# A change to a kernel

A Trainium2 kernel in raw Bass. Each change is traced through the code before it is run; then its result is given, and at the end why.

## The inputs

From the reference program:

~~~python
D_MODEL = 2048
BATCH = 1
SEQ = 512
DEPTH = 2
CHUNK = 64
HEAD_DIM = 64
D_MIX = D_MODEL
A_HEADS = (D_MIX // 2) // HEAD_DIM
A_WIDTH = A_HEADS * HEAD_DIM
A_LEFT_CHUNKS = 8
A_BAND = (A_LEFT_CHUNKS + 1) * CHUNK
MAX_REL_DIST = 128
B_HEADS = (D_MIX - A_WIDTH) // HEAD_DIM
B_WIDTH = B_HEADS * HEAD_DIM
B_KV_HEADS = max(1, B_HEADS // 8)
B_KV_WIDTH = B_KV_HEADS * HEAD_DIM
B_WINDOW = 128
B_BAND_CHUNKS = max(1, B_WINDOW // CHUNK)
B_BAND = B_BAND_CHUNKS * CHUNK
ROPE_THETA = 10000.0
EPS = 1e-6
NEG = -1e30
COL_SIZES = [A_WIDTH, A_WIDTH, A_WIDTH, A_WIDTH, B_WIDTH, B_KV_WIDTH, B_KV_WIDTH, B_WIDTH]
D_IN = sum(COL_SIZES)
SPLITS = [int(v) for v in np.cumsum(COL_SIZES)[:-1]]
kernel_name = "hybrid_chunked_relbias_swa_sink_gated"
_drawn_inputs = setup_inputs
def setup_inputs(seed: int = 0) -> dict:
    key = jax.random.key(seed)
    ks = jax.random.split(key, 8)
    x = jax.random.normal(ks[0], (BATCH, SEQ, D_MODEL), jnp.float32)
    norm_g = 1.0 + 0.02 * jax.random.normal(ks[1], (DEPTH, D_MODEL), jnp.float32)
    w_in = jax.random.normal(ks[2], (DEPTH, D_MODEL, D_IN), jnp.float32) * (D_MODEL ** -0.5)
    a_rel_bias = 0.1 * jax.random.normal(ks[3], (DEPTH, A_HEADS, 2 * MAX_REL_DIST + 1), jnp.float32)
    b_sinks = 0.5 * jax.random.normal(ks[4], (DEPTH, B_HEADS), jnp.float32)
    w_out = jax.random.normal(ks[5], (DEPTH, D_MIX, D_MODEL), jnp.float32) * (D_MIX ** -0.5)
    final_norm_g = 1.0 + 0.02 * jax.random.normal(ks[6], (D_MODEL,), jnp.float32)
    return {"x": x, "norm_g": norm_g, "w_in": w_in, "a_rel_bias": a_rel_bias,
            "b_sinks": b_sinks, "w_out": w_out, "final_norm_g": final_norm_g}
def setup_inputs(seed=0):
    import zlib
    import numpy as np
    out = dict(_drawn_inputs(seed))
    spreads = {}
    factors = {'norm_g': 8.0, 'a_rel_bias': 8.0, 'b_sinks': 8.0, 'final_norm_g': 2.79}
    for name, (base, spread) in spreads.items():
        noise = np.random.default_rng([zlib.crc32(name.encode()), seed]).standard_normal(out[name].shape)
        drawn = base * np.exp(spread * noise) if base else spread * noise
        out[name] = __import__('jax').numpy.asarray(drawn.astype(out[name].dtype))
    for name, factor in factors.items():
        out[name] = (out[name] * factor).astype(out[name].dtype)
    return out
~~~

## The kernel

This version passes the check below. Parts that the changes do not touch are left out, as marked.

~~~python
from contextlib import ExitStack
import numpy as np
import concourse.bass as bass
from concourse import mybir
F32 = mybir.dt.float32
F32R = mybir.dt.float32r
ALU = mybir.AluOpType
ACT = mybir.ActivationFunctionType
P = 128
SEQ = 512
D_MODEL = 2048
DEPTH = 2
# ... lines 13 to 25 left out
PAIRS = A_WIDTH // P
PTS = 4
# ... lines 28 to 37 left out
V_LAYER = PAIRS + 1
ROPES = PAIRS + 1
# ... lines 40 to 42 left out
SUM_END = (OUT_TILES // 2, OUT_TILES // 2 - 1)
SUM_K = 5
CHUNKS = (("s", 0), ("s", 1), ("s", 2), ("s", 3), ("s", 4), ("p", 0), ("p", 1), ("p", 2))
BLOCKS = 7 * P
PLAIN = 4 * P
N_PLAIN = KT // 2 - SUM_K
SUM_PLACES = 3
SUM_TURNS = tuple(len(range(p, SUM_K, SUM_PLACES)) for p in range(SUM_PLACES))
PLAIN_FIRST = (SUM_PLACES * BLOCKS, SUM_PLACES * BLOCKS + PLAIN, SUM_PLACES * BLOCKS - PLAIN)
W11, W12, S3, W22, S1, S2, S4 = range(7)
# ... lines 53 to 59 stand in the diff
IN_FIRST = (0, PLAIN, PLAIN + BLOCKS, PLAIN + 2 * BLOCKS, PLAIN + 3 * BLOCKS)
IN_TURNS = (1, 2, 2, 2, 1)
HI_AHEAD = 3
LO_AHEAD = 2
# ... lines 64 to 69 stand in the diff
PV_A = (8, 14)
HALF_OUT_AT = (8, 14)
SUM_HALVES_AT = (12, 15)
TANH_AT, TURN_V_AT, GATE_AT = 3, 4, 5
HI_Q_AT, LO_Q_AT, HI_K_AT, LO_K_AT = 11, 12, 12, 13
SCORES_B = (2, 5, 8, 11, 15, 18, 21, 24, 28, 31, 34, 37, 41, 44, 47, 50)
TURN_AT = 3
VALUES_AT = 5
TILES_B = (("q", 2), ("q", 3), ("g", 0), ("q", 4), ("q", 5), ("g", 1), ("q", 6), ("q", 7),
           ("g", 2), ("g", 3), ("g", 4), ("g", 5), ("g", 6), ("g", 7))
# ... lines 80 to 92 left out
def trunk(nc, xT, w, rb, sinks, gains, cos, sin, eye, flip, ext, xs, ys, out):
    with ExitStack() as ctx:
# ... lines 95 to 98 left out
        def sem(name):
            return ctx.enter_context(nc.semaphore(name))
# ... lines 101 to 113 left out
        k_st = sb("k_st", [P, 2, 2, SEQ], F32R)
# ... lines 115 to 151 left out
        k_hi2, k_lo2 = k_st[:, 0, :, :], k_st[:, 1, :, :]
# ... lines 153 to 179 left out
        h_sum_lo = sem("h_sum_lo")
# ... lines 181 to 194 left out
        nsink_set = sem("nsink_set")
        acc_done = [sem("acc_done0"), sem("acc_done1")]
        ms_done = sem("ms_done")
        sqrt_done = sem("sqrt_done")
        root_done = sem("root_done")
        spread_done = sem("spread_done")
        rstd_done = sem("rstd_done")
        tanh_done = sem("tanh_done")
        gate_done = sem("gate_done")
        q_hi_done = sem("q_hi_done")
# ... lines 205 to 210 stand in the diff
        v_turned = sem("v_turned")
        v_hi_done = sem("v_hi_done")
        v_done = sem("v_done")
        strips_in = sem("strips_in")
        s_done = sem("s_done")
        biased = sem("biased")
        low_biased = sem("low_biased")
        exp_done = sem("exp_done")
        den_done = sem("den_done")
        rden_done = sem("rden_done")
# ... lines 221 to 256 left out
        def pair_a(L, a):
            return L * (2 * PAIRS) + a
# ... lines 259 to 278 left out
        def chunk(c):
            return slice(c * KC * P, (c + 1) * KC * P)
        def att_a(L, a):
            return pair_a(L, a), L * V_LAYER + a, step_a(L, a)
        def xy_tile(j):
            if isinstance(j, int):
                return xy[:, j, :]
            return xy[:, bass.ds(j, 1), :].rearrange("p o s -> p (o s)")
        def turned_views(pt, ps, e):
            i = e % QT
            first = pt[:, i * P:(i + 1) * P]
            dst = bass.AP(tensor=first.tensor, offset=first.offset,
                          ap=[list(first.ap[0]), [PT_STEP, i + 1], [1, P]])
# ... lines 292 to 299 left out
        def turned_b(n):
            return [(keys, slice(j0 * 256, (j0 + nj) * 256)) for j0, nj, keys in runs(n)]
# ... lines 302 to 310 left out
        def tokens(h):
            return slice(h * SEQ // 2, (h + 1) * SEQ // 2)
# ... lines 313 to 317 left out
        k_f = k_st[:, :, :, :].rearrange("p a h c -> p (a h c)")
        def nth(L, o):
            return sum(SUM_END[l] - SUM_FIRST for l in range(L)) + o - SUM_FIRST
        def place(i):
            kind, n = CHUNKS[i]
            if kind == "s":
                return slice(n % SUM_PLACES * BLOCKS, (n % SUM_PLACES + 1) * BLOCKS)
            return slice(PLAIN_FIRST[n], PLAIN_FIRST[n] + PLAIN)
        def block_of(buf, n, b):
            first = n % SUM_PLACES * BLOCKS + b * P
            return buf[:, first:first + P]
        def y_sum(part, j):
# ... lines 330 to 333 left out
            first = (2048 if i == 3 else 0) + (part * 2 + r) * SEQ
            return buf[:, first:first + SEQ]
# ... lines 336 to 346 left out
        def in_place(i):
            kind, n = IN_CHUNKS[i]
            first = IN_FIRST[IN_PLACE[i]]
            return slice(first, first + (BLOCKS if kind == "s" else PLAIN))
        def in_block(buf, i, b):
            first = IN_FIRST[IN_PLACE[i]] + b * P
            return buf[:, first:first + P]
# ... lines 354 to 358 left out
        def in_passed(eng, L, u, j):
            half, i = divmod(j, 8)
            if i == 7:
                eng.wait_ge(proj_done, tile0(L) + (u * 4) + (2 * half + 3))
            else:
                eng.wait_ge(in_done, L * (IN_PAIRS * 7 + PTS - 1) + (u * 14 + (half * 7 + i + PTS - 14)))
# ... lines 365 to 384 left out
        def carry_wait(eng):
            eng.sem_inc(carried, 1)
        @block.sync
        def _(sp):
# ... lines 389 to 397 left out
            def swap(L, r, tile, src):
                sp.wait_ge(proj_free, tile + 1)
                carry_wait(sp)
                if r:
                    sp.wait_ge(rope_done, L * ROPES + r)
                    carry_wait(sp)
                for i in range(4):
                    sp.dma_start(t_sw[32 * i:32 * i + 32, :], src[32 * (i ^ 1):32 * (i ^ 1) + 32, :]).then_inc(swapped, 16)
            def load_residual(L, j, par):
                with sp.If(L < 1):
                    rows = xT[:, j, :] if isinstance(j, int) else xT[:, bass.ds(j, 1), :].rearrange("p o s -> p (o s)")
# ... lines 409 to 422 left out
            def load_place(l, o, i, lows):
# ... lines 424 to 426 left out
                first = place(i).start
                t, q = divmod(c if kind == "s" else SUM_K + c, PTS)
                sp.dma_start(raw_f[:, first:first + PLAIN], w[n + t][:, q * PLAIN:(q + 1) * PLAIN]
                             ).then_inc((sum_in[c % SUM_PLACES] if kind == "s" else plain_in[c]), 16)
            def load_out(l):
                exchange(l, 1)
                for o in range(SUM_FIRST, SUM_END[l]):
# ... lines 434 to 439 left out
                    for par in range(2):
                        sp.sem_inc(w_in[par], 16)
# ... lines 442 to 453 left out
                else:
                    exchange(l, OUT_TILES // 2 - 1)
            def load_in(T, L, u, j):
                T = T + u * 4
                i = j % 8
                kind, c = IN_CHUNKS[i]
                t, q = divmod(c if kind == "s" else IN_SUM_K + c, PTS)
                first = in_place(i).start
                rows = w_v[bass.ds((T + (j // 8 * 2 + t)) * P, P), q * PLAIN:(q + 1) * PLAIN]
# ... lines 463 to 468 stand in the diff
                sp.dma_start(ys[bass.ds(a * P, P), :], xy[:, Y_STAGE, :]).then_inc(y_kept, 16)
            def load_chunk(n, c):
                sp.dma_start(w_raw[:, n % 2, chunk(c)], w[n][:, chunk(c)]).then_inc(w_first[n][c], 16)
            def load_x(c):
                k, n = X_FIRST[c], X_TILES[c]
                sp.dma_start(xy[:, k:k + n, :], xT[:, k:k + n, :]).then_inc(x_in[c], 16)
            sp.sem_inc(y_kept, 16)
            for c in range(PTS):
                pieces = [i for i in range(len(X_TILES)) if X_FIRST[i] // KC == c]
# ... lines 478 to 490 left out
            for c in range(PTS):
                sp.wait_ge(w_lo_done, c + 1)
                load_chunk(2, c)
            with sp.Fori(0, DEPTH) as L:
                T = tile0(L)
                with sp.If(L > 0):
                    prefetch(T, 0)
                prefetch(T, 1)
                for j in range(4):
# ... lines 500 to 505 stand in the diff
                    for j in range(Y_BEHIND, Y_BEHIND + 16):
# ... lines 507 to 512 stand in the diff
                for j in range(Y_BEHIND, 16):
                    load_in(T, L, PAIRS - 1, j)
                for par in range(2):
                    sp.sem_inc(w_in[par], 32)
                for s in range(2):
# ... lines 518 to 528 stand in the diff
                for s in range(4):
                    prefetch(T + A_SLOTS, s)
                    if s > 0:
                        swap(L, s - 1, T + (A_SLOTS + s - 1), t_q if s == 2 else t_k)
                for s in range(len(TILES_B)):
                    prefetch(T + (A_SLOTS + 4), s)
                    if s > 0 and TILES_B[s - 1][0] == "q":
                        b = TILES_B[s - 1][1]
                        swap(L, b + 1, queries_tile(T, b), t_queries(b))
                sp.wait_ge(q_done, pair_b(L, PAIRS))
                carry_wait(sp)
                with sp.If(L > 0):
                    sp.wait_ge(x_stored, 16 * OUT_TILES)
                for s in range(2):
# ... lines 543 to 545 left out
                carry_wait(sp)
# ... lines 547 to 559 left out
        def _(pe):
# ... lines 561 to 580 left out
                if count is not None:
                    mm.then_inc(count, 1)
            def wait_bank(T, s):
                pe.wait_ge(proj_free, T + (s - 1))
            def turn_v(v):
                pe.wait_ge(proj_free, v)
                for t in range(QT):
                    mm = pe.transpose(ps_o[0][:, t * P:(t + 1) * P], t_v[:, t * P:(t + 1) * P], eye_sb[:, :])
                mm.then_inc(v_turned, 1)
            def scores_a(g, v, e0, e):
# ... lines 591 to 597 stand in the diff
                dst = score_bank(e)[:, 0:n]
                qs = q_st[:, h, i * P:(i + 1) * P]
                if i == 0:
                    both = score_bank(e)[:, 0:2 * P].rearrange("p (w c) -> p w c", w=2)
                    pe.matmul(both, qs, k_st[:, :, h, 0:P], start=True, stop=True).then_inc(s_done, 1)
                    return
                pe.matmul(dst, qs, k_hi2[:, h, 0:n], start=True, stop=False)
                pe.matmul(dst, qs, k_lo2[:, h, 0:n], start=False, stop=True).then_inc(s_done, 1)
            def turn_a(e0, e):
                i = e % QT
# ... lines 608 to 618 left out
                    pe.wait_ge(o_sum, g * 2 + 1)
                pe.wait_ge(pt_done, e0 + (h + 1) * QT)
                for kt in range(QT):
                    for part in (pt_hi, pt_lo):
                        mm = pe.matmul(ps_o[0][:, kt * P:SEQ], a_v[:, kt, h * P:(h + 1) * P],
                                       part[:, kt * (PT_STEP + P):kt * PT_STEP + SEQ],
                                       start=(kt == 0 and part is pt_hi), stop=(kt == QT - 1 and part is pt_lo))
                mm.then_inc(o_done, 1)
            def scores_b(L, n):
                D = n // E_B
                if n % E_B == 0:
                    pe.wait_ge(q_done, pair_b(L, 2 * D + 2))
                if n == 0:
                    pe.wait_ge(k_done, L * V_LAYER + V_LAYER)
                pe.wait_ge(biased, step_b(L, n))
                for j, c, keys in blocks(n):
                    for r in range(2):
                        dst = ps_s[j][:, r * 256:(r + 1) * 256].rearrange("p (w c) -> p w c", w=2)[:, :, 0:keys]
                        mm = pe.matmul(dst, q_b[:, r, c, :, :].rearrange("p h c -> p (h c)"),
                                       k_st[:, :, D // 2, (c + 1) * CHUNK - keys:(c + 1) * CHUNK], start=True, stop=True,
                                       skip_group_check=True)
                mm.then_inc(s_done, 1)
            def turn_b(L, n):
                pe.wait_ge(normed, step_b(L, n) + 1)
                pe.wait_ge(pt_done, step_b(L, n) - 1)
                for j, c, keys in blocks(n):
                    for r in range(2):
# ... lines 646 to 648 left out
            def values_b(L, n):
                kv = n // E_B // 2
                if n == 0:
                    pe.wait_ge(v_done, L * V_LAYER + V_LAYER)
# ... lines 653 to 662 left out
            def attend(att, p):
                g, v, e0 = att
# ... lines 665 to 677 left out
            def unit(T, att):
                for s in range(4):
                    if s > 1:
                        wait_bank(T, s)
                    for pt in range(PTS):
                        p = s * PTS + pt
                        attend(att, p)
# ... lines 685 to 687 left out
            def sum_products_in(L, pair, i, n):
# ... lines 689 to 695 left out
                pe.wait_ge(h_sum_lo, (L * IN_SUM_K + H_ORDER.index(n) + 1) * 2)
# ... lines 697 to 700 left out
                for dst, b, hi, lo in products:
                    first = n == 0 and b in (W11, S1)
                    last = n == IN_SUM_K - 1 and dst not in (c11, c12, c21)
                    wh = in_block(hi_f, i, b)
                    pe.matmul(dst, wh, hi, start=first, stop=False, skip_group_check=True)
# ... lines 706 to 708 left out
            def plain_products_in(pair, i, j):
                (c1, c2), _ = in_banks(pair)
                first = in_place(i).start
                for r, dst in enumerate((c1[:, :], c2[:, :])):
                    for k in range(2):
                        row = 2 * IN_SUM_K + 2 * j + k
                        cols = slice(first + (2 * r + k) * P, first + (2 * r + k + 1) * P)
                        last = j == KT // 2 - IN_SUM_K - 1 and k == 1
# ... lines 717 to 723 left out
            def unit_sums(T, L, u, att):
                for p in range(16):
                    attend(att, p)
                    if p == TURN_V_AT:
                        turn_v(T)
                    i = p % 8
                    kind, n = IN_CHUNKS[i]
                    q = pair_in(L, u, p)
                    if i == 0:
                        pe.wait_ge(in_summed, q * 4 + 4)
                    if i == 1:
                        pe.wait_ge(rows_added, q * 2 + (2 * L + 2))
                    pe.wait_ge(w_lo_done, T * PTS + (p + 1))
                    if kind == "s":
                        sum_products_in(L, p // 8, i, n)
                    else:
                        plain_products_in(p // 8, i, n)
# ... lines 741 to 783 left out
            def sum_products(L, o, n):
# ... lines 785 to 795 left out
                for dst, b, hi, lo in products:
                    first = n == 0 and b in (W11, W12, W22, S1)
                    wh = block_of(hi_f, n, b)
                    mm = pe.matmul(dst, wh, hi, start=first, stop=False, skip_group_check=True)
# ... lines 800 to 803 left out
            def plain_products(L, o, i, j):
                (c1, c2), _ = sum_banks(o)
                first = place(i).start
                for r, dst in enumerate((c1[:, :], c2[:, :])):
                    for k in range(2):
                        row = 2 * SUM_K + 2 * j + k
                        cols = slice(first + (2 * r + k) * P, first + (2 * r + k + 1) * P)
# ... lines 811 to 836 left out
            pe.sem_inc(proj_done, 1)
            pe.sem_inc(rows_done, PTS - 1)
# ... lines 839 to 841 left out
            for L in range(DEPTH):
# ... lines 843 to 855 left out
                with pe.Fori(1, PAIRS) as u:
                    unit_sums(T + u * 4, L, u, att_a(L, u - 1))
                pe.wait_ge(in_summed, (L + 1) * (IN_PAIRS * 4) + 4)
                unit(T + A_SLOTS, att_a(L, PAIRS - 1))
# ... lines 860 to 887 left out
        def _(act):
# ... lines 889 to 908 left out
            def hi_q(src_ready, g):
                src_ready()
                for h in range(2):
                    rows = slice(64 * h, 64 * h + 64)
                    dst = q_st[rows, h, :].rearrange("p (t c) -> p t c", t=QT)
                    src = t_q[rows, :].rearrange("p (t c) -> p t c", t=QT)
                    last = copy(dst, src[:, :, ::-1], scale=SCALE)
                last.then_inc(q_hi_done, 1)
            def hi_q_b(L, b, t):
                act.wait_ge(rope_done, L * ROPES + (b + 2))
                for h in range(2):
# ... lines 920 to 929 stand in the diff
                if e == QT:
                    act.wait_ge(o_done, g * 2 + 1)
                act.wait_ge(turned, e0 + (e + 1))
                dst, src = turned_views(pt_hi, ps_t[0], e)
                copy(dst, src).then_inc(pt_hi_done, 1)
            def hi_p_b(L, n):
                act.wait_ge(turned, step_b(L, n) + 1)
                for keys, cols in turned_b(n):
                    last = copy(pt_b[0][0:keys, n % 2, cols], ps_t[n % 2][0:keys, cols])
                last.then_inc(pt_hi_done, 1)
# ... lines 940 to 948 left out
            def softmax_b(L, n, other):
# ... lines 950 to 953 left out
                other()
# ... lines 955 to 968 left out
            def half_out_b(L, n):
                act.wait_ge(o_done, out_b(L, n) + 1)
                for h in range(2):
                    last = copy(t_halves(n, slice(64 * h, 64 * h + 64)), out_cols(n, slice(64 - 64 * h, P - 64 * h), h))
# ... lines 973 to 976 left out
            def attend(att, p, tile, other=lambda: None):
                g, v, e0 = att
# ... lines 979 to 982 left out
                if p not in TURN_A:
                    other()
                if p in SCORES_A:
                    exp_a(e0, SCORES_A.index(p))
                if p in TURN_A:
                    other()
                if p in HALF_OUT_AT:
                    half_out(g, HALF_OUT_AT.index(p), tile)
            def attend_b(L, point, other=lambda: None):
# ... lines 992 to 996 left out
                for n in scores:
                    softmax_b(L, n, other)
                if not scores:
                    other()
            def square(L, j, half, par):
                act.wait_ge(x_ready, L * KT + (j + 1))
                act.wait_ge(acc_done[par], L * (KT // 2 - par) + half)
                nc.scalar.activation(sq[par], xy_tile(j), ACT.Square).then_inc(sq_done, 1)
            def scale_h(L, first, last):
                if first == 0:
                    act.wait_ge(h_lo_done, L * KT + KT)
                    if L > 0:
                        act.wait_ge(x_stored, 16 * OUT_TILES)
                for k in h_tiles()[first:last]:
                    nc.scalar.activation(xy[:, k, :], xy[:, k, :], ACT.Copy,
                                         scale=gain_sb[:, L * KT + k:L * KT + k + 1]).then_inc(h_scaled, 1)
            def hi_h_sums(L, m):
                if m == 0:
# ... lines 1015 to 1021 stand in the diff
                for n in range(first, last):
                    act.wait_ge(y_summed, (L * SUM_K + n + 1) * 4)
                    for j in (2 * n, 2 * n + 1):
                        copy(y_sum(0, j), xy[:, j, :]).then_inc(y_sum_hi, 1)
            def hi_place(l, o, i):
                kind, n = CHUNKS[i]
                if kind == "s":
                    act.wait_ge(w_summed, (nth(l, o) * SUM_K + n + 1) * 4)
                else:
                    act.wait_ge(plain_in[n], (nth(l, o) + 1) * 16)
# ... lines 1032 to 1062 left out
            def hi_in(T, L, u, j):
                i = j % 8
                kind, n = IN_CHUNKS[i]
                if kind == "s":
                    act.wait_ge(in_wsum, (pair_in(L, u, j) * IN_SUM_K + (n + 1)) * 4)
                else:
                    act.wait_ge(in_raw[IN_PLACE[i]], raw_count(L, u, j))
                in_passed(act, L, u, j - 4)
                copy(hi_f[:, in_place(i)], raw_f[:, in_place(i)]).then_inc(w_hi_done, 1)
            def hi_next(T, L, c):
                if c == 0:
                    act.wait_ge(w_in[0], T * 8 + 16)
                in_passed(act, L, PAIRS - 1, 12 + c)
                copy(w_hi[:, 0, chunk(c)], w_raw[:, 0, chunk(c)]).then_inc(w_hi_done, 1)
            def copy_p1(L, u, p):
                q = pair_in(L, u, p)
# ... lines 1079 to 1088 stand in the diff
                    if p == HALF_OUT_AT[0]:
                        act.wait_ge(h_sum_lo, (L + 1) * (2 * IN_SUM_K))
# ... lines 1091 to 1096 stand in the diff
                        hi_v_a(att[1])
                    if p % 8 == SUM_AT:
                        copy_p1(L, u, p)
                    if p == HI_Q_AT:
                        hi_q(lambda: act.wait_ge(proj_free, T + 1), g)
                    if p == HI_K_AT:
                        hi_k(lambda: act.wait_ge(proj_free, T + 2))
            def unit(T, L, att, nxt):
                hi_next(T, L, PTS - 1)
                for s in range(4):
                    for pt in range(PTS):
                        p = s * PTS + pt
                        attend(att, p, PAIRS - 1, lambda: split_w(T, s + 1, pt))
                        if p == TANH_AT:
                            gate(T - 2, t_gate)
                        if p == TURN_V_AT:
                            hi_v_a(att[1])
                        duties(T, L, p, nxt)
            def duties(T, L, p, nxt):
                kind, g = nxt
                if kind == "a_first":
                    if p == 12:
                        hi_q(lambda: act.wait_ge(proj_free, T + 1), g)
# ... lines 1120 to 1126 stand in the diff
                for point in points:
                    if point == 0:
                        hi_q_b(L, 1, t_k)
                    attend_b(L, point, lambda: split(point))
                    if point == 1:
                        hi_v_b(L * V_LAYER + PAIRS)
                    if point in Q_AT:
                        for i in range(2):
                            hi_q_b(L, Q_AT.index(point) * 2 + 2 + i, t_queries(i))
                    if point and point % PTS == 0:
# ... lines 1137 to 1159 left out
            for L in range(DEPTH):
                T = tile0(L)
                load_table(1)
                for c in range(PTS):
# ... lines 1164 to 1169 left out
                    for k in range(c * KC, (c + 1) * KC):
                        if L < 1:
                            if k in X_FIRST:
                                act.wait_ge(x_in[X_FIRST.index(k)], 16)
                                act.sem_inc(x_ready, X_TILES[X_FIRST.index(k)])
# ... lines 1175 to 1186 left out
                act.sem_inc(w_hi_done, PTS)
# ... lines 1188 to 1200 left out
                for s in (2, 3):
                    for pt in range(PTS):
                        p = s * PTS + pt
                        if p == 2 * PTS + 2:
                            root(L)
                        if s == 2:
                            split_w(T, 3, pt)
                        if p in SCALE_AT:
                            scale_h(L, *SCALE_AT[p])
                        if p in H_SUMS_AT:
                            hi_h_sums(L, H_SUMS_AT.index(p))
# ... lines 1212 to 1220 stand in the diff
                parts = (part_done, L * (PTS - 1))
                def hi_y(k):
                    if k == 0:
                        act.wait_ge(y_back, 16 * (L + 1))
                    if k % KC == 0 and k // KC < PTS - 1:
                        act.wait_ge(rows[0], rows[1] + (k // KC + 1))
                    if k == KT - KC:
                        act.wait_ge(proj_done, O + 1)
                    if k in (0, KT - 2, KT - 1):
                        act.wait_ge(y_done, pair_b(L, PAIRS - 1) + {0: -1, KT - 2: 0, KT - 1: 1}[k])
                    copy(act_hi[:, k, :], xy[:, k, :]).then_inc(y_hi_done, 1)
                def hi_ys(first, last):
                    for k in range(first, last):
# ... lines 1234 to 1265 left out
                carry_wait(act)
# ... lines 1267 to 1292 left out
        def _(dve):
# ... lines 1294 to 1306 left out
            def lo_q(g):
                dve.wait_ge(q_hi_done, g + 1)
                for h in range(2):
                    own, other = slice(64 * h, 64 * h + 64), slice(64 - 64 * h, 128 - 64 * h)
                    dst = q_st[other, h, :].rearrange("p (t c) -> p t c", t=QT)
                    hi = q_st[own, h, :].bitcast(F32).rearrange("p (t c) -> p t c", t=QT)
                    src = t_q[own, :].rearrange("p (t c) -> p t c", t=QT)
                    last = low(dst, src[:, :, ::-1], hi, SCALE)
                last.then_inc(q_done, 1)
            def lo_q_b(L, b, t):
                dve.wait_ge(q_hi_done, pair_b(L, b) + 1)
                for h in range(2):
                    own, other = slice(64 * h, 64 * h + 64), slice(64 - 64 * h, 128 - 64 * h)
# ... lines 1320 to 1330 stand in the diff
                dve.wait_ge(v_hi_done, v + 1)
                low(a_v[:, :, 64:192].rearrange("p t (r c) -> p t r c", r=2),
                    ps_o[0][:, :].rearrange("p (t r c) -> p t r c", t=QT, r=2),
                    v_st[:, 0:1024].bitcast(F32).rearrange("p (t r c) -> p t r c", t=QT, c=64)[:, :, 0::3, :]
                    ).then_inc(v_done, 1)
            def lo_v_b(v):
                dve.wait_ge(v_hi_done, v + 1)
                src = ps_o[0][:, :].rearrange("p (t g c) -> p g t c", t=QT, g=2)
                hi = v_own[:, :, :, 0:64].bitcast(F32)
                low(v_own[:, :, :, 64:P], src, hi)
                low(v_shift[64:P, :, 1:QT, 64:P], src[0:64, :, 1:QT, :], hi[0:64, :, 1:QT, :])
                low(v_shift[0:64, :, 1:QT, 64:P], src[64:P, :, 0:QT - 1, :], hi[64:P, :, 0:QT - 1, :]).then_inc(v_done, 1)
            def bias_a(v, i0, e0, e):
# ... lines 1344 to 1348 left out
                carry_wait(dve)
                bias = strips[:, e // QT, SEQ - n:SEQ]
                if e % QT == 0:
# ... lines 1352 to 1354 left out
                    carry_wait(dve)
# ... lines 1356 to 1360 left out
            def bias_b(L, n):
# ... lines 1362 to 1364 left out
                carry_wait(dve)
# ... lines 1366 to 1376 left out
            def normalise_b(L, n):
# ... lines 1378 to 1383 left out
                for j0, nj, keys in runs(n):
                    rows = probs[:, n % 2, j0 * 256:(j0 + nj) * 256].rearrange("p (b c) -> p b c", c=P)[:, :, 0:keys]
                    first = rden[:, n % 2, j0 * 2:(j0 + nj) * 2]
                    inverse = bass.AP(tensor=first.tensor, offset=first.offset,
                                      ap=[list(first.ap[0]), [1, nj * 2], [0, keys]])
                    last = nc.vector.tensor_tensor(rows, rows, inverse, ALU.mult)
# ... lines 1390 to 1404 left out
            def sum_halves_b(L, n):
                dve.wait_ge(o_half, out_b(L, n) + 1)
                D, e = divmod(n, E_B)
                for h in range(2):
                    rows = slice(64 * h, 64 * h + 64)
                    y = xy[rows, PAIRS + 2 * D:PAIRS + 2 * D + 2, e * P:(e + 1) * P].rearrange("p r (j c) -> p r j c", j=2)
                    last = nc.vector.tensor_tensor(y, out_cols(n, rows, h), t_halves(n, rows), ALU.add)
                last.then_inc(o_sum, 1)
            def sum_halves(g, h, tile):
                dve.wait_ge(o_half, g * 2 + (h + 1))
                rows = slice(64 * h, 64 * h + 64)
                nc.vector.tensor_tensor(xy[rows, tile, :], ps_o[0][rows, :], xy[rows, tile, :], ALU.add).then_inc(o_sum, 1)
            def xy_rows(rows, j):
                if isinstance(j, int):
# ... lines 1419 to 1437 left out
            def attend(att, p, L, ab, tile, other=lambda: None):
                g, v, e0 = att
                if p in SCORES_A:
                    bias_a(v, L * PAIRS + ab, e0, SCORES_A.index(p))
                other()
# ... lines 1443 to 1460 left out
            def duties(T, L, p, nxt):
                kind, g, v = nxt
                if kind == "a_first":
# ... lines 1464 to 1466 left out
                        take(T, 1, t_k, ps=ps_o[1])
                    if p == 13:
                        lo_q(g)
                        lo_k(v)
                    if p == 14:
                        take(T, 2, t_graw, 0.5, ps=ps_o[0])
                if kind == "b":
                    if p == 4:
                        take(T, 0, t_k)
# ... lines 1476 to 1482 stand in the diff
                    if p == 13:
                        lo_q_b(L, 0, t_q)
            def lo_in(T, j):
                dve.wait_ge(w_hi_done, T * PTS + (j + 1))
                i = j % 8
                low(lo_f[:, in_place(i)], raw_f[:, in_place(i)], hi_f[:, in_place(i)].bitcast(F32)).then_inc(w_lo_done, 1)
            def lo_next(T, c):
                dve.wait_ge(w_hi_done, T * PTS + (c + 1))
                low(w_lo[:, 0, chunk(c)], w_raw[:, 0, chunk(c)], w_hi[:, 0, chunk(c)].bitcast(F32)).then_inc(w_lo_done, 1)
# ... lines 1492 to 1518 left out
            def unit_sums(T, L, u, att, ab, g, v, first=False, last=False):
                for p in range(16):
                    def other():
                        if last and p + LO_AHEAD >= 16:
                            lo_next(tile0(L) + A_SLOTS, p + LO_AHEAD - 16)
                        else:
                            lo_in(T, p + LO_AHEAD)
                    if p == 0 and not first:
                        take_pair(T - 4, L, u - 1, 1, GATES_VALUES)
                    if p == 8:
                        take_pair(T, L, u, 0, QUERIES_KEYS)
                    attend(att, p, L, ab, Y_STAGE, other)
                    if p == 0 and not first:
# ... lines 1532 to 1539 stand in the diff
                        gate(att[0])
                    if p % 8 == SUM_AT:
                        sum_of_products_in(L, u, p)
                    if p == LO_Q_AT:
                        lo_q(g)
                    if p == LO_K_AT:
                        lo_k(v)
            def sum_last_h(L):
                n = H_ORDER[0]
                dve.wait_ge(h_scaled, L * (2 * IN_SUM_K) + 2)
# ... lines 1550 to 1558 left out
            def lo_h_sums(L, m):
                if m == 0:
                    dve.wait_ge(presum, L * 2 + 2)
                for i in (2 * m, 2 * m + 1):
                    j = h_tiles()[i]
                    dve.wait_ge(h_sum_hi, L * (2 * IN_SUM_K) + (i + 1))
                    low(h_sum(1, j), xy[:, j, :], h_sum(0, j).bitcast(F32)).then_inc(h_sum_lo, 1)
            def unit(T, L, att, ab, nxt):
                for c in range(LO_AHEAD, PTS - 1):
                    lo_next(T, c)
                for s in range(4):
                    for pt in range(PTS):
                        p = s * PTS + pt
                        def other():
# ... lines 1573 to 1578 left out
                        attend(att, p, L, ab, ab, other)
                        if p == 0:
                            scale_pair(L, PAIRS - 1, 1, GATES_VALUES)
                        if p == TURN_V_AT:
                            lo_v_a(att[1])
                        if p == GATE_AT:
                            gate(att[0])
                        duties(T, L, p, nxt)
                split_w(T, 4, PTS - 1)
            def phase_b(L, T, points, split):
                B = T + (A_SLOTS + 4)
                for point in points:
# ... lines 1591 to 1603 left out
                    if point == 1:
                        lo_v_b(L * V_LAYER + PAIRS)
# ... lines 1606 to 1614 left out
            def residual(L, j, half, par, n):
                dve.wait_ge(proj_done, n + 2)
                dve.wait_ge(res_in[par], (L * (OUT_TILES // 2) + half) * 16 + 16)
# ... lines 1618 to 1620 left out
                dve.sem_inc(proj_free, 1)
# ... lines 1622 to 1664 left out
            def add_products(l, o):
# ... lines 1666 to 1670 left out
                dve.sem_inc(proj_free, 2)
# ... lines 1672 to 1728 left out
            def sum_odd(L, j, half, src=sq[1], count=None):
                dve.wait_ge(sq_done, L * KT + (j + 1) if count is None else count)
                if isinstance(half, int) and half == 0:
                    nc.vector.tensor_copy(acc[1], src).then_inc(acc_done[1], 1)
                else:
                    dve.wait_ge(acc_done[1], L * (KT // 2 - 1) + half)
                    nc.vector.tensor_tensor(acc[1], acc[1], src, ALU.add).then_inc(acc_done[1], 1)
            def invert_root(L):
                dve.wait_ge(sqrt_done, L + 1)
                nc.vector.reciprocal(r_cols[:, :], r_cols[:, :]).then_inc(root_done, 1)
# ... lines 1739 to 1742 left out
            dve.sem_inc(in_summed, 4)
# ... lines 1744 to 1747 left out
            for L in range(DEPTH):
# ... lines 1749 to 1765 left out
                dve.sem_inc(w_lo_done, PTS)
# ... lines 1767 to 1770 left out
                    nc.vector.tensor_copy(ext_sb[:, 0:EXT - REL], far).then_inc(ext_made, 1)
                for pt in range(PTS - 1):
                    split_w(T, 2, pt)
                if L < 1:
                    sums_even_first((0, 2))
                split_w(T, 2, PTS - 1)
                if L < 1:
                    sums_even_first(range(4, KT, 2))
                for s in (2, 3):
                    for pt in range(PTS):
# ... lines 1781 to 1786 stand in the diff
                        if s == 2:
                            split_w(T, 3, pt)
                        elif pt > PTS - 1 - LO_AHEAD:
# ... lines 1790 to 1803 stand in the diff
                    dve.wait_ge(nsink_set, 1)
                if L > 0:
                    nc.vector.memset(strips[64:P, :, SEQ - CHUNK:SEQ], NEG).then_inc(strips_set, 1)
                    dve.wait_ge(strips_set, 1)
                    dve.wait_ge(x_stored, 16 * OUT_TILES)
                    carry_wait(dve)
                unit_sums(T + 4, L, 1, att_a(L, 0), 0, pair_a(L, 1), L * V_LAYER + 1, first=True)
                with dve.Fori(2, PAIRS - 1) as u:
                    unit_sums(T + u * 4, L, u, att_a(L, u - 1), u - 1, pair_a(L, u), L * V_LAYER + u)
                u = PAIRS - 1
                unit_sums(T + u * 4, L, u, att_a(L, u - 1), u - 1, pair_a(L, u), L * V_LAYER + u, last=True)
                unit(T + A_SLOTS, L, att_a(L, PAIRS - 1), PAIRS - 1, ("b", None, None))
                O = T + IN_TILES
                def lo_ys(first, last):
                    for k in range(first, last):
# ... lines 1819 to 1854 left out
                carry_wait(dve)
# ... lines 1856 to 1902 left out
        def _(pool):
            def sum_even(L, j, half, src=sq[0], count=None):
                pool.wait_ge(sq_done, L * KT + (j + 1) if count is None else count)
                if isinstance(half, int) and half == 0:
                    carry_wait(pool)
                    nc.gpsimd.tensor_copy(acc[0], src).then_inc(acc_done[0], 1)
                else:
                    pool.wait_ge(acc_done[0], L * (KT // 2) + half)
                    nc.gpsimd.tensor_tensor(acc[0], acc[0], src, ALU.add).then_inc(acc_done[0], 1)
            def rope(n, src, L, i):
                r = L * ROPES + i
                pool.wait_ge(proj_free, n + 1)
                if i:
                    pool.wait_ge(rope_done, r)
# ... lines 1917 to 1920 left out
                nc.gpsimd.tensor_tensor(src, t_cos, t_sw, ALU.add).then_inc(rope_done, 1)
            def sum_h(L, m):
                n = H_ORDER[m]
                pool.wait_ge(h_scaled, L * (2 * IN_SUM_K) + (2 * m + 2))
                y11, y12 = left_right(xy[:, 2 * n, :])
                y21, y22 = left_right(xy[:, 2 * n + 1, :])
                done = L * (4 * IN_SUM_K - 4) + (m - 1) * 4
# ... lines 1928 to 1934 left out
            def sum_w_in(L, u, j):
                i = j % 8
                n = IN_CHUNKS[i][1]
                done = pair_in(L, u, j) * (4 * IN_SUM_K) + n * 4
# ... lines 1939 to 1949 left out
            with pool.Fori(0, DEPTH) as L:
                for m in range(1, IN_SUM_K):
                    sum_h(L, m)
                with pool.Fori(1, PAIRS) as u:
# ... lines 1954 to 1958 left out
                carry_wait(pool)
# ... lines 1960 to 1965 left out
                with pool.Fori(1, OUT_TILES // 2 - 1) as o:
# ... lines 1967 to 2028 left out
~~~

## The check

Each version is built for the chip and then run in the instruction-level simulator with its race detector on. The run must end, and the outputs must be finite and agree with the reference within bounds. A version can fail by a data race, a semaphore race, a deadlock, NaN or inf, wrong values, a read of memory that it has not written, or a refusal by the build. The simulator fills memory that was never written with NaN and refuses most reads of bytes that still belong to an earlier tile. The race detector takes semaphore waits and drains, with what follows from them, as order. Queue order serves between TensorE's matmuls and transposes, except in the row-tile case below; on another engine it does not order a compute instruction's write after an earlier compute instruction's read, whatever the distance. It also counts as data races, when nothing orders them, two engines on one PSUM bank and 32-partition quadrant, reads included; two matmuls from different row tiles of one tiling mode into one bank and quadrant; and two Pool instructions in which different Q7 cores both read or both write the same 16 partitions, the cores being counted from each operand's start partition. A wait on an engine's compute instruction covers its earlier compute instructions. Most reads of SBUF or PSUM bytes last written under another tensor's name are refused, padding included.

## Change 1, to the kernel above

~~~diff
--- before.py
+++ after.py
@@ -53,7 +53,8 @@
 IN_SUM_K = 5
 IN_CHUNKS = (("p", 0), ("s", 0), ("s", 1), ("s", 2), ("s", 3), ("s", 4), ("p", 1), ("p", 2))
 H_ORDER = (4, 0, 1, 2, 3)
-H_SUMS_AT = (10, 11, 12, 14, 15)
+H_SUMS_AT = (10, 11, 13, 14)
+H_SUMS_AFTER = {1: 1, 3: 2, 4: 4}
 SCALE_AT = {8: (0, 5), 9: (5, 7), 10: (7, 2 * IN_SUM_K)}
 IN_PAIRS = 2 * (PAIRS - 1)
 IN_PLACE = (0, 1, 2, 3, 4, 1, 2, 3)
@@ -64,6 +65,7 @@
 Y_STAGE = 6
 Y_BEHIND = 7
 STRIPS_BEHIND = 17
+KEYS_BEHIND = 20
 SUM_AT = 6
 SCORES_A = (0, 1, 3, 4, 6, 7, 9, 10)
 TURN_A = (2, 4, 5, 6, 8, 9, 11, 12)
@@ -205,6 +207,7 @@
         q_done = sem("q_done")
         k_hi_done = sem("k_hi_done")
         k_done = sem("k_done")
+        k_copied = sem("k_copied")
         swapped = sem("swapped")
         rope_cos = sem("rope_cos")
         rope_done = sem("rope_done")
@@ -463,6 +466,12 @@
                 sp.wait_ge(w_lo_done, T * PTS + (j - 3))
                 carry_wait(sp)
                 sp.dma_start(raw_f[:, first:first + PLAIN], rows).then_inc(in_raw[IN_PLACE[i]], 16)
+            def copy_k(v):
+                sp.wait_ge(k_done, v + 1)
+                carry_wait(sp)
+                for h in range(2):
+                    own, other = slice(64 * h, 64 * h + 64), slice(64 - 64 * h, P - 64 * h)
+                    sp.dma_start(k_st[other, :, h, :].bitcast(F32), k_st[own, :, h, :].bitcast(F32)).then_inc(k_copied, 16)
             def keep_y(L, a):
                 sp.wait_ge(y_done, pair_a(L, a) + 1)
                 carry_wait(sp)
@@ -500,6 +509,7 @@
                     load_in(T, L, 1, j)
                 sp.wait_ge(ext_out, 16)
                 load_strips(L, 0)
+                copy_k(L * V_LAYER)
                 for j in range(4, Y_BEHIND):
                     load_in(T, L, 1, j)
                 with sp.Fori(1, PAIRS - 1) as u:
@@ -507,6 +517,8 @@
                         load_in(T, L, u, j)
                         if j == STRIPS_BEHIND:
                             load_strips(L, u)
+                        if j == KEYS_BEHIND:
+                            copy_k(L * V_LAYER + u)
                     for par in range(2):
                         sp.sem_inc(w_in[par], 32)
                     keep_y(L, u - 1)
@@ -518,11 +530,13 @@
                     sp.wait_ge(w_lo_done, (T + A_SLOTS) * PTS + (s - 1))
                     sp.dma_start(w_raw[:, s, :], w_v[bass.ds(T * P + (A_SLOTS + s) * P, P), :]).then_inc(w_in[s], 16)
                 load_strips(L, PAIRS - 1)
+                copy_k(L * V_LAYER + (PAIRS - 1))
                 sp.wait_ge(proj_done, T + A_SLOTS)
                 carry_wait(sp)
                 for dst, src in ((cos_sb, cos), (sin_sb, sin)):
                     sp.dma_start(dst[:, :], src).then_inc(tables_in, 16)
                 sp.wait_ge(proj_done, T + (A_SLOTS + 1))
+                sp.sem_inc(k_copied, 32)
                 sp.wait_ge(y_kept, L * (16 * (PAIRS - 2)) + 16 * (PAIRS - 1))
                 carry_wait(sp)
                 sp.dma_start(xy[:, 0:PAIRS - 2, :], ys.rearrange("(t p) c -> p t c", p=P)).then_inc(y_back, 16)
@@ -591,7 +605,7 @@
                 h, i = divmod(e, QT)
                 if e == 0:
                     pe.wait_ge(q_done, g + 1)
-                    pe.wait_ge(k_done, v + 1)
+                    pe.wait_ge(k_copied, (v + 1) * 32)
                 if e >= 2:
                     pe.wait_ge(biased, e0 + (e - 1))
                 n = (i + 1) * P
@@ -920,10 +934,10 @@
                     rows = slice(64 * h, 64 * h + 64)
                     last = copy(q_b[rows, b % 2, :, h, :], t[rows, :].rearrange("p (n c) -> p n c", c=CHUNK), scale=SCALE)
                 last.then_inc(q_hi_done, 1)
-            def hi_k(src_ready):
+            def hi_k(src_ready, halves=lambda h: (h,)):
                 src_ready()
                 for h in range(2):
-                    for half in range(2):
+                    for half in halves(h):
                         last = copy(k_hi2[64 * half:64 * half + 64, h, :], t_k[64 * h:64 * h + 64, :])
                 last.then_inc(k_hi_done, 1)
             def hi_p(g, e0, e):
@@ -1015,7 +1029,8 @@
                     act.wait_ge(last_summed, (L + 1) * 4)
                 else:
                     act.wait_ge(h_summed, (L * (IN_SUM_K - 1) + m) * 4)
-                    act.wait_ge(h_sum_lo, (L * IN_SUM_K + m) * 2)
+                if m in H_SUMS_AFTER:
+                    act.wait_ge(h_sum_lo, (L * IN_SUM_K + H_SUMS_AFTER[m]) * 2)
                 for j in h_tiles()[2 * m:2 * m + 2]:
                     copy(h_sum(0, j), xy[:, j, :]).then_inc(h_sum_hi, 1)
             def hi_y_sums(L, first, last):
@@ -1079,10 +1094,10 @@
                 in_passed(act, L, u, p // 8 * 8 + 5)
                 act.wait_ge(rows_added, q * 2 + (2 * L + 2))
                 copy(in_w1[:, 0:SEQ // 2], in_banks(p // 8)[1][0][:, 0:SEQ // 2]).then_inc(in_copied, 1)
-            def unit_sums(T, L, u, att, g):
+            def unit_sums(T, L, u, att, g, first=False, last=False):
                 for p in range(16):
                     def other():
-                        if isinstance(u, int) and p + HI_AHEAD >= 16:
+                        if last and p + HI_AHEAD >= 16:
                             hi_next(tile0(L) + A_SLOTS, L, p + HI_AHEAD - 16)
                         else:
                             hi_in(T, L, u, p + HI_AHEAD)
@@ -1091,6 +1106,8 @@
                         act.wait_ge(y_kept, L * (16 * (PAIRS - 2)) + u * 16)
                         carry_wait(act)
                     attend(att, p, Y_STAGE, other)
+                    if p == 1 and first:
+                        hi_h_sums(L, IN_SUM_K - 1)
                     if p == TANH_AT:
                         gate(T - 2, t_gate)
                     if p == TURN_V_AT:
@@ -1120,7 +1137,7 @@
                         hi_k(lambda: act.wait_ge(proj_free, T + 2))
                 if kind == "b":
                     if p == 11:
-                        hi_k(lambda: act.wait_ge(rope_done, L * ROPES + 1))
+                        hi_k(lambda: act.wait_ge(rope_done, L * ROPES + 1), lambda h: range(2))
                     if p == 12:
                         hi_q_b(L, 0, t_q)
             def phase_b(L, T, points, split):
@@ -1212,9 +1229,10 @@
                         if s == 3 and pt > 0:
                             hi_in(T, L, 1, pt - 1)
                         duties(T, L, p, ("a_first", pair_a(L, 0)))
-                with act.Fori(1, PAIRS - 1) as u:
+                unit_sums(T + 4, L, 1, att_a(L, 0), pair_a(L, 1), first=True)
+                with act.Fori(2, PAIRS - 1) as u:
                     unit_sums(T + u * 4, L, u, att_a(L, u - 1), pair_a(L, u))
-                unit_sums(T + (PAIRS - 1) * 4, L, PAIRS - 1, att_a(L, PAIRS - 2), pair_a(L, PAIRS - 1))
+                unit_sums(T + (PAIRS - 1) * 4, L, PAIRS - 1, att_a(L, PAIRS - 2), pair_a(L, PAIRS - 1), last=True)
                 unit(T + A_SLOTS, L, att_a(L, PAIRS - 1), ("b", None))
                 O = T + IN_TILES
                 rows = (rows_done, L * ROWS_LAYER + (PTS - 1))
@@ -1320,11 +1338,11 @@
                     last = low(q_b[other, b % 2, :, h, :], t[own, :].rearrange("p (n c) -> p n c", c=CHUNK),
                                q_b[own, b % 2, :, h, :].bitcast(F32), SCALE)
                 last.then_inc(q_done, 1)
-            def lo_k(v):
+            def lo_k(v, halves=lambda h: (h,)):
                 dve.wait_ge(k_hi_done, v + 1)
                 for h in range(2):
                     own = slice(64 * h, 64 * h + 64)
-                    for half in range(2):
+                    for half in halves(h):
                         last = low(k_lo2[64 * half:64 * half + 64, h, :], t_k[own, :], k_hi2[own, h, :].bitcast(F32))
                 last.then_inc(k_done, 1)
             def lo_v_a(v):
@@ -1476,7 +1494,7 @@
                     if p == 8:
                         take(T, 1, t_q)
                     if p == 12:
-                        lo_k(L * V_LAYER + PAIRS)
+                        lo_k(L * V_LAYER + PAIRS, lambda h: range(2))
                     if p == 12:
                         dve.wait_ge(k_done, L * V_LAYER + V_LAYER)
                         take(T, 2, t_k)
@@ -1532,8 +1550,8 @@
                         scale_pair(L, u - 1, 1, GATES_VALUES)
                     if p == 8:
                         scale_pair(L, u, 0, QUERIES_KEYS)
-                    if p == 0 and first:
-                        lo_h_sums(L, IN_SUM_K - 1)
+                    if p < 2 and first:
+                        lo_h_sums(L, p + 3)
                     if p == TURN_V_AT:
                         lo_v_a(att[1])
                     if p == GATE_AT:
@@ -1781,6 +1799,8 @@
                         p = s * PTS + pt
                         if p == 2 * PTS + 1:
                             presum_squares(L)
+                        if p == 2 * PTS + 2:
+                            invert_root(L)
                         if p == 3 * PTS:
                             take_rstd(L)
                         duties(T, L, p, ("a_first", pair_a(L, 0), L * V_LAYER))
@@ -1790,14 +1810,13 @@
                             lo_in(T + 4, pt - (PTS - LO_AHEAD))
                         if p == 9:
                             sum_last_h(L)
-                        if p == 2 * PTS + 2:
-                            invert_root(L)
-                        if p in H_SUMS_AT[:-1]:
+                        if p in H_SUMS_AT[:2]:
                             lo_h_sums(L, H_SUMS_AT.index(p))
                 dve.wait_ge(k_done, L * V_LAYER + 1)
                 take(T, 3, t_v, ps=ps_t[1])
                 dve.wait_ge(proj_free, T + 4)
                 dve.sem_inc(rows_added, 2)
+                lo_h_sums(L, 2)
                 if L < 1:
                     dve.wait_ge(const_in, 16 * N_CONST)
                     nc.vector.tensor_scalar(nsink[:, :], psink[:, :], -1.0, None, ALU.mult).then_inc(nsink_set, 1)
~~~

### Trace

1. The diff, hunk by hunk:
   - H_SUMS_AT shrinks to (10, 11, 13, 14), and H_SUMS_AFTER = {1: 1, 3: 2, 4: 4} is new.
   - KEYS_BEHIND = 20 is new, as is the semaphore k_copied.
   - SP gains `copy_k(v)`: two DMAs in k_st, each adding 16 to k_copied.
   - SP calls it for pair 0, for u in the loop at j == 20, and for PAIRS - 1. It also adds `sp.sem_inc(k_copied, 32)` after a proj_done wait.
   - PE `scores_a` waits for k_copied at (v + 1) * 32 instead of k_done.
   - ACT `hi_k` and DVE `lo_k` write only half h for A pairs and both halves for B.
   - ACT `hi_h_sums` waits for h_sum_lo by table, and m = 4 moves to unit 1, p == 1.
   - ACT `unit_sums` gets first/last, and unit 1 is peeled from the loop.
   - DVE `lo_h_sums` runs m = 0, 1 at p = 10, 11, m = 2 after the slots, and m = 3, 4 at p = 0, 1 of unit 1. `invert_root` moves ahead of duties.

2. Which rows does each writer of k_st fill? For h = 0, ACT and DVE write rows 0:64 of both parts, and the DMA copies them to rows 64:128. For h = 1, rows 64:128 are copied to rows 0:64, in a different h column. The two DMAs touch disjoint bytes. Both sides are viewed as F32 with equal shapes [64, 2, 512], so nothing is cast and HWDGE may issue them. All 128 rows are written before `scores_a` if k_copied is honest.

3. Does the DMA see landed data? `sp.wait_ge(k_done, v + 1)` follows `lo_k`, which waited for k_hi_done. Both the ACT and DVE writes are covered. Closed.

4. May the DMA overwrite keys that PE still reads? `lo_k` for pair u is at p = 13 of unit u. The last scores of pair u-1 are at p = 10, and `bias_a` in DVE's attend works on those scores. In the printed lines, `pe.wait_ge(biased, e0 + (e - 1))` ties biased to the scores. The wait lines of `bias_a` and `exp_a` are left out. On the natural reading, DVE has waited for s_done of e = 7 before p = 13, and k_done carries that to SP. No printed line contradicts it.

5. Does SP block the loads at j == 20? `load_in` for j = 20 first waits for w_lo_done at T*PTS + 17, which is chunk 16. DVE splits that chunk at p = 14 of unit u, after `lo_k` at p = 13. So k_done u is already met. For pair 0 the copy stands before the load of j = 4. DVE reaches p = 13 of the first slots with chunks of index below 4 only, so there is no cycle.

6. Counts of k_copied: V_LAYER is PAIRS + 1. Each layer makes PAIRS copies of 32: pair 0, u = 1 to PAIRS - 2, and PAIRS - 1. The extra 32 brings the layer to V_LAYER * 32. With v = L * V_LAYER + a, layer 1 starts at the right base. The totals agree.

7. Can a wait on k_copied be met by the wrong increments inside the A pairs? Copy v+1 is issued after k_done v+2, and that hangs on scores of pair v that waited for (v + 1) * 32. Each full count of two DMAs is therefore closed before the next begins.

8. Is the last copy closed in the same way before `sp.sem_inc(k_copied, 32)`? SP issues `copy_k(L * V_LAYER + (PAIRS - 1))`, then waits for proj_done at T + A_SLOTS, issues two table DMAs, waits for proj_done at T + (A_SLOTS + 1), and adds 32. No wait on k_copied stands between. The order would need that proj_done value to come after PE's own wait for this pair.

9. What does proj_done = T + A_SLOTS + 1 mean? PE starts it with `pe.sem_inc(proj_done, 1)`, so it counts one more than the tiles done. `residual` for tile n waits for n + 2, which agrees. `in_passed` for half 1, i = 7 waits for tile0 + u*4 + 5, that is, the four tiles of unit u. For u = PAIRS - 1 this is T + A_SLOTS + 1, taking A_SLOTS as 4 * PAIRS. That is supported by `unit_sums(T + (PAIRS - 1) * 4, ...)` being followed by `unit(T + A_SLOTS, ...)`.

10. Could that value instead come from the first tile of `unit(T + A_SLOTS)`? ACT's `unit` begins with `hi_next(T, L, PTS - 1)`, whose `in_passed(act, L, PAIRS - 1, 15)` waits for exactly this value before splitting the last quarter of w for that tile. If the tile's own completion were needed, ACT and PE would wait on each other in the passing code. So the value is reached when the last unit of sums finishes.

11. Where is PE's wait for the last pair? `unit(T + A_SLOTS, att_a(L, PAIRS - 1))` calls `attend(att, p)`, which reaches `scores_a` with e = 0 in the new unit. It follows the p = 15 products that complete proj_done at T + A_SLOTS + 1. The increment reaches SP without PE having passed `pe.wait_ge(k_copied, (v + 1) * 32)`.

12. Numbers for L = 0, PAIRS = 8: before the last copy, k_copied is 224. PE waits for 256. Two DMAs bring 16 each, and the sequencer brings 32 at once. With no DMA landed, 224 + 32 = 256 already passes PE. The Trainium skill's DMA page says that only the full completion increment shows landed data, and that early increments from another source on one semaphore can fill the count. Here the plain increment fills it. Even if timing lands the DMAs first, nothing orders the plain increment with the wait, so different increments can meet it. The consequence is also a possible read of half-copied keys by PE.

13. Does the following `y_kept` wait or the `carry_wait` help? Both stand after the `sem_inc`, so neither orders it.

14. The h sums: PE needs h_sum_lo of 4 at p = 1, 6 at p = 2, 8 at p = 3 and 10 at p = 4. DVE gives 4 by slot 11, 6 after the slots, 8 at p = 0 and 10 at p = 1. ACT's m = 3 waits for 4, and its m = 4 waits for 8, which DVE gives at p = 0. DVE's m = 4 at p = 1 needs ACT's m = 4, placed after ACT's attend, whose biased step DVE has already done. No cycle appears. The buffer index of `h_sum` is left out.

15. `invert_root` still precedes `take_rstd` at p = 12, and `duties` for "a_first" prints nothing at p = 10 that depends on it. ACT's `last` flag replaces the integer test correctly for unit 1. B keys keep both halves and k_done, so they close.

16. Weighing: the copy's rows, counts and loop placement hold. The fault is the padding increment of k_copied, unordered with both the last pair's DMA increments and PE's wait for them. It stands in every layer regardless of timing. The data race on k_st depends on it and ranks second. The forecast is a semaphore race.

Verdict before the run: it fails with a semaphore race (chance of passing: 13 in 100).

### Result

The version failed with a semaphore race.

~~~text
SemaphoreRace: SP (I-584) increments semaphore 170:k_copied from 256 to 288 and is not ordered after PE (I-1999)'s wait for it >= 256, which can be met by SP (I-575) (incremented it to 240), SP (I-576) (incremented it to 256) and also by this update: on hardware the wait may pass after either.
~~~

## Trying a fix

Step 12 found this fault: SP (I-584) is `sp.sem_inc(k_copied, 32)`, 256 to 288; I-575 and I-576, to 240 and 256, are the last `copy_k`; PE (I-1999) waits for 256. The repair must order the plain increment after those two, which only an SP wait supplies directly.

~~~diff
--- before.py
+++ after.py
@@ -537,4 +537,5 @@
                     sp.dma_start(dst[:, :], src).then_inc(tables_in, 16)
                 sp.wait_ge(proj_done, T + (A_SLOTS + 1))
+                sp.wait_ge(k_copied, (L * V_LAYER + PAIRS) * 32)
                 sp.sem_inc(k_copied, 32)
                 sp.wait_ge(y_kept, L * (16 * (PAIRS - 2)) + 16 * (PAIRS - 1))
~~~

SP now waits for 256 in layer 0 and 544 in layer 1, exactly what the last pair's PE wait counts. The padding is ordered after both DMAs, so it can no longer stand in for them, and the totals stay the same. No cycle arises, since both DMAs are issued before the wait and need nothing further. What remains is a fault in layer 1 or in the moved sums of h, whose buffers rest on left-out lines. Chance of passing: 80 in 100.

The patched version passed the check.

The run confirms that the added SP wait closes the race and that no second fault shows; the patched version was not run on a chip. This is a cure, and the change stays whole. It gives up SP's freedom to issue the `y_back` load before the last copy lands. "must order the plain increment after those two" is too strong: an order after PE's wait would also do. The forecast marked its doubt about left-out lines.

## Why change 1 failed

The rule follows from the message and from how waits for at least a count are judged. An increment that the wait did not count is safe when it is ordered after the wait or after the increments that the wait counted. `proj_done` gave neither order. Before the change PE waited for `k_done`, which DVE raises itself in `lo_k`, with no DMA and no padding in the count.

A chip could be harmed: 224 + 32 = 256 with no DMA of the last pair landed, so PE could read uncopied keys. The DMA page of the Trainium skill requires the full completion increment from the DMAs themselves. No chip run shows it.

The trace in hindsight. The forecast of the trace was right. Steps 8 to 13 decided it, and those steps hold. The message settles the doubt of steps 9 to 11 on whether `proj_done` orders the increment after PE's wait. Step 6 counted the total rightly, 8 * 32 + 32 = 288, but a right total says nothing of order. Steps 4, 11 and 15 leaned on left-out lines of `bias_a`, PE `attend` and `duties`. The second hazard, half-copied keys in `k_st`, followed from the same increment. It is gone from the patched version, where the padding comes after both DMAs have landed.

To carry over. When a plain increment pads a DMA completion count to keep a per-layer base, check that it is ordered after the pending DMAs' increments, or after every wait on that semaphore that those DMAs are meant to meet.
